# Hybrid layer: latent attention, bidirectional state-space mixing, gated feed-forward network

A Trainium2 kernel in Tile, and a series of changes to it. Each change is traced through the code, then its result is given.

The kernel runs one layer over 256 tokens as a list of jobs, each of which loads one weight block into `raw`, splits it into float32r high and low parts on ScalarE and VectorE, and multiplies it on TensorE into PSUM. In the main loop a job first runs its `sides`, the functions that `at(slot, fn)` placed there, then its `mm`, then its `post` functions and `evac`. Intermediate tiles share slots by tag: 28 of `pg`, 24 of `p1`, and four PSUM banks each for `g` and `s`. Semaphores follow from the accesses that the code makes to each tile, in the order in which it makes them, so a read is covered only if its write was emitted earlier. Attention for a head pair is spread over the jobs after its `QK` job by `att1`, `att2` and `att3`, which leave their output in `oT` for the `w_oa` jobs.

## The inputs

The reference program's inputs, by name, type and shape:

~~~text
x: float32 [1, 256, 2048]
positions: int32 [1, 256]
norm_mix_w: float32 [1, 2048]
w_in: float32 [1, 2048, 15552]
q_norm_w: float32 [1, 512]
w_uq: float32 [1, 512, 3072]
kv_norm_w: float32 [1, 512]
w_ukv: float32 [1, 512, 4096]
w_o_attn: float32 [1, 2048, 2048]
ssd_conv_w: float32 [1, 5, 6144]
ssd_conv_b: float32 [1, 6144]
a_log_fwd: float32 [1, 64]
a_log_bwd: float32 [1, 64]
dt_bias_fwd: float32 [1, 64]
dt_bias_bwd: float32 [1, 64]
ssd_d: float32 [1, 64]
ssd_norm_w: float32 [1, 4096]
w_o_ssd: float32 [1, 4096, 2048]
w_out: float32 [1, 2048, 2048]
norm_ffn_w: float32 [1, 2048]
ffn_w_up: float32 [1, 2048, 11264]
ffn_conv_w: float32 [1, 3, 11264]
ffn_conv_b: float32 [1, 11264]
ffn_w_down: float32 [1, 5632, 2048]
norm_final_w: float32 [2048]
~~~

## The kernel

This version passes the check below.

~~~python
import numpy as np
from contextlib import ExitStack
import concourse.bass as bass
import concourse.tile as tile
from concourse import mybir
from concourse._compat import with_exitstack
F32 = mybir.dt.float32
F32R = mybir.dt.float32r
I32 = mybir.dt.int32
AF = mybir.ActivationFunctionType
ALU = mybir.AluOpType
AX = mybir.AxisListType
P = 128
S = 256
D = 2048
KD = D // P
H_MLA = 16
G = 8
NFF = 44
EPS = 1e-6
QSCALE = (128 + 64) ** -0.5
_VEC = [("nmix", 16), ("qn", 4), ("kvn", 4), ("cw", 240), ("cb", 48), ("dtb", 1), ("alog", 1),
        ("dsk", 32), ("ssdn", 32), ("nffn", 16), ("fcw", 264), ("fcb", 88), ("nfin", 16)]
VOFF, _o = {}, 0
for _n, _k in _VEC:
    VOFF[_n] = _o
    _o += _k
NVEC = _o
C_ID, C_U, C_L, C_PERM, C_INVF, C_SGN = 0, 128, 256, 384, 512, 513
NCONST = 514
class Job:
    def __init__(self, src, nb, mm, evac):
        self.src, self.nb, self.mm, self.evac = src, nb, mm, evac
        self.sides, self.post = [], []
@with_exitstack
def tile_bidir_hybrid_layer(ctx: ExitStack, tc, xT, pos, vec, cst, w_in, w_r, w_v, w_qk, w_oa,
                            w_os, w_out, w_up, w_dn, out, RAWB=3, HB=5, NPG=28, NP1=24):
    nc = tc.nc
    cp = ctx.enter_context(tc.tile_pool(name="cp", bufs=1))
    wp = ctx.enter_context(tc.tile_pool(name="wp", bufs=1))
    pp = ctx.enter_context(tc.tile_pool(name="pp", bufs=1))
    gps = ctx.enter_context(tc.tile_pool(name="gps", bufs=4, space=bass.MemoryType.PSUM))
    sps = ctx.enter_context(tc.tile_pool(name="sps", bufs=4, space=bass.MemoryType.PSUM))
    dr = ctx.enter_context(tc.tile_pool(name="dr", bufs=1, space=bass.MemoryType.DRAM))
    act, dve, pe = nc.scalar, nc.vector, nc.tensor
    def page(shape, dt=F32, name="pg"):
        return pp.tile(shape, dt, tag="pg", bufs=NPG, name=name)
    def p1(shape=(P, S), dt=F32, name="p1"):
        return pp.tile(list(shape), dt, tag="p1", bufs=NP1, name=name)
    def gpsum(shape):
        return gps.tile(shape, F32, tag="g", name="g")
    def spsum(shape):
        return sps.tile(shape, F32, tag="s", name="s")
    def f32(ap):
        return ap.bitcast(F32)
    V = cp.tile([P, NVEC], F32, name="V")
    CT = cp.tile([P, NCONST], F32, name="CT")
    nc.scalar.dma_start(V[:, :16], vec[:, :16])
    xpg = []
    def load_x(q):
        t = page([P, 4, S], name=f"x{q}")
        nc.sync.dma_start(t, xT[:, 4 * q:4 * q + 4, :])
        xpg.append(t)
    ones = cp.tile([P, P], F32, name="ones")
    dve.memset(ones, 1.0)
    epsc = cp.tile([P, 1], F32, name="epsc")
    dve.memset(epsc, EPS)
    def vcol(name, i=0):
        o = VOFF[name] + i
        return V[:, o:o + 1]
    ident, U, L, PERM = (CT[:, o:o + P] for o in (C_ID, C_U, C_L, C_PERM))
    jobs = []
    raws = {}
    halves = []
    def load(i):
        if i >= len(jobs) or i in raws:
            return
        j = jobs[i]
        t = wp.tile([P, 16, P], F32, tag="raw", bufs=RAWB, name="raw")
        raws[i] = t
        if i == 0:
            for h in range(2):
                load_x(2 * h)
                nc.sync.dma_start(t[:, 8 * h:8 * h + 8, :], j.src[:, 8 * h:8 * h + 8, :])
                load_x(2 * h + 1)
        else:
            nc.sync.dma_start(t[:, :j.nb, :], j.src)
    hl = {}
    hptr = [0]
    def split_to(n):
        while hptr[0] < min(n, len(halves)):
            i, h, nb = halves[hptr[0]]
            r = raws[i][:, 8 * h:8 * h + nb, :]
            wh = wp.tile([P, 8, P], F32R, tag="wh", bufs=HB, name="wh")
            wl = wp.tile([P, 8, P], F32R, tag="wl", bufs=HB, name="wl")
            act.activation(wh[:, :nb, :], r, AF.Copy)
            dve.tensor_sub(wl[:, :nb, :], r, f32(wh[:, :nb, :]))
            hl[hptr[0]] = (wh, wl)
            hptr[0] += 1
    def mm3(ps, wH, wL, xH, xL, first, last):
        pe.matmul(ps, lhsT=wH, rhs=xH, start=first, stop=False)
        pe.matmul(ps, lhsT=wH, rhs=xL, start=False, stop=False)
        pe.matmul(ps, lhsT=wL, rhs=xH, start=False, stop=last)
    def dense(src, nb, get, evac, cell=None, k0=0, ktot=None):
        cell = {} if cell is None else cell
        ktot = nb if ktot is None else ktot
        def mm(h, n, wh, wl):
            if k0 == 0 and h == 0:
                cell["ps"] = gpsum([P, S])
            for b in range(n):
                k = k0 + 8 * h + b
                xh, xl = get(k)
                mm3(cell["ps"], wh[:, b, :], wl[:, b, :], xh, xl, k == 0, k == ktot - 1)
        def ev():
            if k0 + nb == ktot:
                evac(cell["ps"])
        j = Job(src, nb, mm, ev)
        jobs.append(j)
        return j
    def token_sums(accs):
        ss = spsum([P, 2])
        for c in range(2):
            for i, a in enumerate(accs):
                pe.matmul(ss[:, c:c + 1], lhsT=a[:, c * P:(c + 1) * P], rhs=ones[:, :1], start=i == 0,
                          stop=i == len(accs) - 1)
        return ss
    def rsqrt_tok(ss, n):
        r = cp.tile([P, 2], F32, tag="rt", bufs=3, name="rtok")
        act.activation(r, ss, AF.Sqrt, scale=1.0 / n, bias=epsc)
        dve.reciprocal(r, r)
        return r
    def spread(r):
        dg = p1((P, 2, P), name="dg")
        ps = spsum([P, S])
        for c in range(2):
            dve.tensor_scalar(dg[:, c, :], ident, r[:, c:c + 1], None, ALU.mult)
            pe.matmul(ps[:, c * P:(c + 1) * P], lhsT=ones, rhs=dg[:, c, :], start=True, stop=True)
        return ps
    def rsqrt_of(accs, n, name):
        ps = spread(rsqrt_tok(token_sums(accs), n))
        r = p1(name=name)
        act.activation(r, ps, AF.Copy)
        return r
    nHL, xHL, r_x = {}, {}, {}
    def emit_xw(q):
        hi, lo = page([P, 4, S], F32R, name="xH"), page([P, 4, S], F32R, name="xL")
        for k in range(4):
            x, w = xpg[q][:, k, :], vcol("nmix", 4 * q + k)
            act.activation(hi[:, k, :], x, AF.Identity, scale=w)
            dve.scalar_tensor_tensor(lo[:, k, :], x, w, f32(hi[:, k, :]), ALU.mult, ALU.subtract)
        xHL[q] = (hi, lo)
    def emit_xsq():
        acc = page([P, 4, S], name="xacc")
        act.activation(acc, xpg[0], AF.Square)
        for q in range(1, 4):
            sq = page([P, 4, S], name="xsq")
            act.activation(sq, xpg[q], AF.Square)
            dve.tensor_add(acc, acc, sq)
        dve.tensor_add(acc[:, 0:2, :], acc[:, 0:2, :], acc[:, 2:4, :])
        r_x["acc"] = acc
    def emit_xr():
        acc = r_x.pop("acc")
        r_x["t"] = rsqrt_tok(token_sums([acc[:, 0, :], acc[:, 1, :]]), D)
        ps = spread(r_x["t"])
        r_x["r"] = p1(name="r_x")
        act.activation(r_x["r"], ps, AF.Copy)
    def emit_n(q):
        hi, lo = page([P, 4, S], F32R, name="nH"), page([P, 4, S], F32R, name="nL")
        for k in range(4):
            x = xpg[q][:, k, :]
            dve.scalar_tensor_tensor(x, x, vcol("nmix", 4 * q + k), r_x["r"], ALU.mult, ALU.mult)
        act.activation(hi, xpg[q], AF.Copy)
        dve.tensor_sub(lo, xpg[q], f32(hi))
        nHL[q] = (hi, lo)
    def getx(k):
        hi, lo = xHL[k // 4]
        return hi[:, k % 4, :], lo[:, k % 4, :]
    def getn(k):
        hi, lo = nHL[k // 4]
        return hi[:, k % 4, :], lo[:, k % 4, :]
    rot = {}
    def emit_rope_tables():
        cosT = rot["c"] = p1(name="cosT")
        sinT = rot["s"] = p1(name="sinT")
        pi_ = p1(dt=I32, name="posi")
        nc.scalar.dma_start(pi_, pos.broadcast_to([P, S]))
        a = p1(name="ang")
        k = p1(name="angk")
        kh = p1(name="angkh")
        dve.tensor_copy(a, pi_)
        dve.tensor_scalar(a, a, CT[:, C_INVF:C_INVF + 1], None, ALU.mult)
        MAGIC = 12582912.0
        dve.tensor_scalar(k, a, float(np.float32(1.0 / (2 * np.pi))), MAGIC, ALU.mult, ALU.add)
        dve.tensor_scalar(k, k, MAGIC, None, ALU.subtract)
        dve.tensor_scalar(kh, k, 1.0 / 2048.0, MAGIC, ALU.mult, ALU.add)
        dve.tensor_scalar(kh, kh, MAGIC, 2048.0, ALU.subtract, ALU.mult)
        dve.tensor_sub(k, k, kh)
        rest = 2 * np.pi
        for bits in (9, 21, 33):
            c = float(np.floor(rest * 2.0 ** bits) / 2.0 ** bits)
            rest -= c
            for t in (kh, k):
                dve.scalar_tensor_tensor(a, t, -c, a, ALU.mult, ALU.add)
        lim = float(np.nextafter(np.float32(np.pi), np.float32(0)))
        dve.tensor_scalar(a, a, lim, -lim, ALU.min, ALU.max)
        act.activation(sinT, a, AF.Sin)
        act.activation(cosT, a, AF.Sin, scale=0.5)
        dve.tensor_mul(cosT, cosT, cosT)
        dve.tensor_scalar(cosT, cosT, -2.0, 1.0, ALU.mult, ALU.add)
        dve.tensor_scalar(sinT, sinT, CT[:, C_SGN:C_SGN + 1], None, ALU.mult)
    def rope(q, oH, oL):
        sw = spsum([P, S])
        pe.matmul(sw, lhsT=PERM, rhs=q, start=True, stop=True)
        t = p1(name="rt")
        dve.tensor_mul(t, sw, rot["s"])
        dve.tensor_mul(q, q, rot["c"])
        dve.tensor_add(t, t, q)
        act.activation(oH, t, AF.Copy)
        dve.tensor_sub(oL, t, f32(oH))
    lat = {}
    def lat_evac(which, m):
        def ev(ps):
            if m == 0:
                lat[which] = page([P, 4, S], name=which)
                lat[which + "s"] = p1(name=which + "s")
            sq = lat[which + "s"] if m == 0 else p1(name="sq1")
            act.activation(lat[which][:, m, :], ps, AF.Copy)
            act.activation(sq, ps, AF.Square)
            if m:
                dve.tensor_add(lat[which + "s"], lat[which + "s"], sq)
        return ev
    def lat_norm(which, wname):
        u = cp.tile([P, 2], F32, tag="rt", bufs=3, name="u")
        dve.tensor_mul(u, token_sums([lat[which + "s"]]), r_x["t"])
        dve.tensor_mul(u, u, r_x["t"])
        v = rsqrt_tok(u, 512)
        dve.tensor_mul(v, v, r_x["t"])
        ps = spread(v)
        r = p1(name="r_" + which)
        act.activation(r, ps, AF.Copy)
        t = lat[which]
        for k in range(4):
            dve.scalar_tensor_tensor(t[:, k, :], t[:, k, :], vcol(wname, k), r, ALU.mult, ALU.mult)
        hi, lo = page([P, 4, S], F32R, name="latH"), page([P, 4, S], F32R, name="latL")
        act.activation(hi, t, AF.Copy)
        dve.tensor_sub(lo, t, f32(hi))
        lat[which + "HL"] = (hi, lo)
    dts = {}
    dtok = p1((P, 2, P), name="dtok")
    acs = p1((P, 2, P), name="acs")
    wsuf = cp.tile([P, 2, 64], F32, name="wsuf")
    nea = cp.tile([P, 1], F32, name="nea")
    acsD = dr.tile([2, P, P], F32, name="acsD")
    def dt_evac(ps):
        v = p1(name="dtv")
        dve.tensor_scalar(v, ps, vcol("dtb"), None, ALU.add)
        dts["v"] = v
    def dt_softplus():
        v = dts["v"]
        act.activation(nea, vcol("alog"), AF.Exp)
        e, t, t2, o = p1(name="e"), p1(name="t"), p1(name="t2"), p1(name="o")
        act.activation(e, v, AF.Abs)
        act.activation(e, e, AF.Exp, scale=-1.0)
        dve.tensor_scalar(t, e, 2.0, None, ALU.add)
        dve.reciprocal(t, t)
        dve.tensor_mul(t, t, e)
        dve.tensor_mul(t2, t, t)
        n = 9
        dve.tensor_scalar(o, t2, 2.0 / (2 * n + 1), 2.0 / (2 * n - 1), ALU.mult, ALU.add)
        for k in range(n - 2, -1, -1):
            dve.tensor_mul(o, o, t2)
            dve.tensor_scalar(o, o, 2.0 / (2 * k + 1), None, ALU.add)
        dve.tensor_mul(o, o, t)
        dve.scalar_tensor_tensor(o, v, 0.0, o, ALU.max, ALU.add)
        dts["dt"] = o
        a = p1(name="a")
        dve.tensor_scalar(a, o, nea, -1.0, ALU.mult, ALU.mult)
        dts["a"] = a
    def dt_tokens():
        ps = spsum([P, 2, S])
        for i, nm in enumerate(("dt", "a")):
            for c in range(2):
                pe.transpose(ps[:, i, c * P:(c + 1) * P], dts[nm][:, c * P:(c + 1) * P], ident)
        at = p1((P, 2, P), name="atok")
        act.activation(dtok, ps[:, 0, :].rearrange("p (c h) -> p c h", c=2), AF.Copy)
        act.activation(at, ps[:, 1, :].rearrange("p (c h) -> p c h", c=2), AF.Copy)
        dts["at"] = at
    def dt_cumsum():
        at = dts["at"]
        ps = spsum([P, 2, P])
        tot = spsum([P, 2, 64])
        for c in range(2):
            pe.matmul(ps[:, c, :64], lhsT=U, rhs=at[:, c, :64], start=True, stop=True)
            pe.matmul(ps[:, c, 64:], lhsT=L, rhs=at[:, c, 64:], start=True, stop=True)
            pe.matmul(tot[:, c, :], lhsT=ones, rhs=at[:, c, 64 * c:64 * c + 64], start=True, stop=True)
        act.activation(acs, ps, AF.Copy)
        w = p1((P, 2, 64), name="w")
        for c in range(2):
            h = slice(64 * c, 64 * c + 64)
            dve.tensor_sub(w[:, c, :], tot[:, c, :], acs[:, c, h])
        act.activation(w, w, AF.Exp)
        for c in range(2):
            h = slice(64 * c, 64 * c + 64)
            dve.tensor_mul(wsuf[:, c, :], w[:, c, :], dtok[:, c, h])
    def dt_rows():
        ps = spsum([P, 2, P])
        for c in range(2):
            pe.transpose(ps[:, c, :], acs[:, c, :], ident)
        row = p1((P, 2, P), name="row")
        act.activation(row, ps, AF.Copy)
        for c in range(2):
            nc.sync.dma_start(acsD[c], row[:, c, :])
    qk, vv, rp, oT = {}, {}, {}, {}
    kr = {}
    def kr_evac(ps):
        t = p1(name="krf")
        act.activation(t, ps, AF.Copy)
        dts["krf"] = t
    def kr_rope():
        kr[0], kr[1] = p1(dt=F32R, name="krH"), p1(dt=F32R, name="krL")
        rope(dts["krf"], kr[0], kr[1])
    def r_job(i):
        hi, lo = lat["qHL"]
        cell = {}
        def mm(h, n, wh, wl):
            ps = gpsum([P, 2, S])
            cell[h] = ps
            for b in range(2):
                for k in range(4):
                    mm3(ps[:, b, :], wh[:, 4 * b + k, :], wl[:, 4 * b + k, :], hi[:, k, :], lo[:, k, :],
                        k == 0, k == 3)
            t = page([P, 2, S], name="rf")
            act.activation(t, ps, AF.Copy)
            cell["f", h] = t
        def ev():
            pass
        def ro():
            for h in range(2):
                t = page([P, 2, 2, S], F32R, name="rp")
                for b in range(2):
                    rope(cell["f", h][:, b, :], t[:, 0, b, :], t[:, 1, b, :])
                rp[2 * i + h] = t
        j = Job(w_r[i], 16, mm, ev)
        jobs.append(j)
        return j, ro
    def v_job(i):
        hi, lo = lat["kvHL"]
        cell = {}
        def mm(h, n, wh, wl):
            if h == 0:
                cell["ps"] = [gpsum([P, 512]), gpsum([P, 512])]
            wH = wh.rearrange("p (k b) m -> p k (b m)", k=2)
            wL = wl.rearrange("p (k b) m -> p k (b m)", k=2)
            for t in range(2):
                ts = slice(t * P, (t + 1) * P)
                for kk in range(2):
                    k = 2 * h + kk
                    ps = cell["ps"][t]
                    pe.matmul(ps, lhsT=hi[:, k, ts], rhs=wH[:, kk, :], start=k == 0, stop=False)
                    pe.matmul(ps, lhsT=hi[:, k, ts], rhs=wL[:, kk, :], start=False, stop=False)
                    pe.matmul(ps, lhsT=lo[:, k, ts], rhs=wH[:, kk, :], start=False, stop=k == 3)
        def ev():
            vh, vl = page([P, 2, 512], F32R, name="vh"), page([P, 2, 512], F32R, name="vl")
            for t in range(2):
                act.activation(vh[:, t, :], cell["ps"][t], AF.Copy)
                dve.tensor_sub(vl[:, t, :], cell["ps"][t], f32(vh[:, t, :]))
            vv[i] = (vh, vl)
        j = Job(w_v[i], 16, mm, ev)
        jobs.append(j)
        return j
    def qk_job(i):
        def mm(h, n, wh, wl):
            hi, lo = lat["qHL" if h == 0 else "kvHL"]
            ps = gpsum([P, 2, S])
            for b in range(2):
                for k in range(4):
                    mm3(ps[:, b, :], wh[:, 4 * b + k, :], wl[:, 4 * b + k, :], hi[:, k, :], lo[:, k, :],
                        k == 0, k == 3)
            t = page([P, 2, 2, S], F32R, name="qk")
            act.activation(t[:, 0], ps, AF.Copy)
            dve.tensor_sub(t[:, 1], ps, f32(t[:, 0]))
            qk[i, h] = t
        j = Job(w_qk[i], 16, mm, lambda: None)
        jobs.append(j)
        return j
    att = {}
    def att1(h):
        q, k = qk[h // 2, 0], qk[h // 2, 1]
        b = h % 2
        r = rp[h // 4]
        rb, ro = (h // 2) % 2, 64 * (h % 2)
        ps = spsum([P, 2, S])
        for c in range(2):
            cs = slice(c * P, (c + 1) * P)
            mm3(ps[:, c, :], q[:, 0, b, cs], q[:, 1, b, cs], k[:, 0, b, :], k[:, 1, b, :], True, False)
            mm3(ps[:, c, :], r[ro:ro + 64, 0, rb, cs], r[ro:ro + 64, 1, rb, cs],
                kr[0][ro:ro + 64, :], kr[1][ro:ro + 64, :], False, True)
        m = cp.tile([P, 6], F32, tag="sm", bufs=4, name="sm")
        dve.tensor_reduce(m[:, 0:2], ps, AX.X, ALU.max)
        dve.tensor_scalar(m[:, 0:2], m[:, 0:2], -QSCALE, None, ALU.mult)
        p = page([P, 2, S], name="p")
        for c in range(2):
            act.activation(p[:, c, :], ps[:, c, :], AF.Exp, bias=m[:, c:c + 1], scale=QSCALE,
                           accum_out=m[:, 2 + c:3 + c])
        dve.reciprocal(m[:, 4:6], m[:, 2:4])
        for c in range(2):
            dve.tensor_scalar(p[:, c, :], p[:, c, :], m[:, 4 + c:5 + c], None, ALU.mult)
        att[h] = p
    def att2(h):
        p = att.pop(h)
        ps = spsum([P, 2, S])
        for kb in range(2):
            for c in range(2):
                pe.transpose(ps[:, kb, c * P:(c + 1) * P], p[:, c, kb * P:(kb + 1) * P], ident)
        t = page([P, 2, 2, S], F32R, name="pT")
        act.activation(t[:, 0], ps, AF.Copy)
        dve.tensor_sub(t[:, 1], ps, f32(t[:, 0]))
        att[h, "T"] = t
    def att3(h):
        t = att.pop((h, "T"))
        vh, vl = vv[h // 4]
        d = slice((h % 4) * P, (h % 4) * P + P)
        ps = spsum([P, S])
        for kb in range(2):
            mm3(ps, vh[:, kb, d], vl[:, kb, d], t[:, 0, kb, :], t[:, 1, kb, :], kb == 0, kb == 1)
        if h % 2 == 0:
            oT[h // 2] = page([P, 2, 2, S], F32R, name="oT")
        o = oT[h // 2]
        act.activation(o[:, 0, h % 2, :], ps, AF.Copy)
        dve.tensor_sub(o[:, 1, h % 2, :], ps, f32(o[:, 0, h % 2, :]))
    def geto(k):
        return oT[k // 2][:, 0, k % 2, :], oT[k // 2][:, 1, k % 2, :]
    ta, ts_ = {}, {}
    def gate_evac(store, m):
        def ev(ps):
            if m % 4 == 0:
                store[m // 4] = page([P, 4, S], name="gate")
            act.activation(store[m // 4][:, m % 4, :], ps, AF.Tanh, scale=0.5)
        return ev
    mixD = dr.tile([4, P, 4, S], F32, name="mixD")
    def oa_evac(m):
        def ev(ps):
            t = ta[m // 4]
            dve.scalar_tensor_tensor(t[:, m % 4, :], t[:, m % 4, :], 1.0, ps, ALU.add, ALU.mult)
            if m % 4 == 3:
                nc.sync.dma_start(mixD[m // 4], t)
        return ev
    class Grp:
        pass
    grp = [Grp() for _ in range(G)]
    ypg = {}
    ssd_ss = {}
    def conv5(ps, cb, o):
        act.activation(o, ps, AF.Identity, scale=vcol("cw", 2 * 48 + cb), bias=vcol("cb", cb))
        for k, a, b in ((0, slice(2, S), slice(0, S - 2)), (1, slice(1, S), slice(0, S - 1)),
                        (3, slice(0, S - 1), slice(1, S)), (4, slice(0, S - 2), slice(2, S))):
            dve.scalar_tensor_tensor(o[:, a], ps[:, b], vcol("cw", k * 48 + cb), o[:, a], ALU.mult, ALU.add)
        act.activation(o, o, AF.Silu)
    def bc_evac(g, which):
        def ev(ps):
            o = p1(name="bcf")
            conv5(ps, (32 if which == "B" else 40) + g, o)
            hi, lo = p1(dt=F32R, name="bcH"), p1(dt=F32R, name="bcL")
            act.activation(hi, o, AF.Copy)
            dve.tensor_sub(lo, o, f32(hi))
            setattr(grp[g], which, (hi, lo))
        return ev
    def x_evac(g, j):
        def ev(ps):
            if j == 0:
                grp[g].x = page([P, 4, S], name="xs")
            conv5(ps, 4 * g + j, grp[g].x[:, j, :])
        return ev
    def z_evac(g, j):
        def ev(ps):
            if j == 0:
                grp[g].z = page([P, 4, S], name="sz")
            act.activation(grp[g].z[:, j, :], ps, AF.Silu)
        return ev
    def ssd_load(g):
        q = grp[g]
        q.F, q.B_ = {}, {}
        for c in range(2):
            for d, st in ((0, q.F), (1, q.B_)):
                st[c] = page([P, 8, P], name="FB")
                r0 = 64 * d + 8 * g
                nc.sync.dma_start(st[c], acsD[c:c + 1, r0:r0 + 8, :].broadcast_to([P, 8, P]))
    def ssd_decay(g, c):
        q = grp[g]
        F, B = q.F[c], q.B_[c]
        if c == 0:
            q.pr = page([P, 4, S], name="pr")
        for hh in range(2):
            hs = slice(64 * hh, 64 * hh + 64)
            act.activation(q.pr[hs, :, c * P:(c + 1) * P], (B if c == 0 else F)[hs, hh::2, :], AF.Exp)
        for h in range(8):
            i = 8 * g + h
            dve.tensor_scalar(F[:, h, :], F[:, h, :], acs[:, c, i:i + 1], None, ALU.subtract)
            dve.scalar_tensor_tensor(F[:, h, :], B[:, h, :], acs[:, c, 64 + i:65 + i], F[:, h, :],
                                     ALU.subtract, ALU.min)
        act.activation(F, F, AF.Exp)
    def ssd_cb(g):
        q = grp[g]
        ps = spsum([P, 2, S])
        for c in range(2):
            cs = slice(c * P, (c + 1) * P)
            mm3(ps[:, c, :], q.B[0][:, cs], q.B[1][:, cs], q.C[0], q.C[1], True, True)
        v = ps.rearrange("p c (d l) -> p (c d) l", d=2)
        q.cU, q.cL, q.cX = p1((P, 2, P), name="cU"), p1((P, 2, P), name="cL"), p1((P, 2, P), name="cX")
        diag = v[:, 0::3, :]
        dve.tensor_tensor(q.cU, diag, U.unsqueeze(1).broadcast_to([P, 2, P]), ALU.mult)
        dve.tensor_tensor(q.cL, diag, L.unsqueeze(1).broadcast_to([P, 2, P]), ALU.mult)
        act.activation(q.cX, v[:, 1:3, :], AF.Copy)
    def ssd_p(g, c):
        q = grp[g]
        B = q.B_[c]
        for h in range(8):
            i = 8 * g + h
            dve.tensor_scalar(B[:, h, :], q.cL[:, c, :], dtok[:, c, 64 + i:65 + i], None, ALU.mult)
            dve.scalar_tensor_tensor(B[:, h, :], q.cU[:, c, :], dtok[:, c, i:i + 1], B[:, h, :],
                                     ALU.mult, ALU.add)
    def ssd_g(g, c):
        q = grp[g]
        dve.tensor_mul(q.F[c], q.F[c], q.B_[c])
    def ssd_xt(g):
        q = grp[g]
        q.xt = page([P, 2, 512], name="xt")
        q.xw = page([P, 2, 512], name="xw")
        for c in range(2):
            ps = spsum([P, 512])
            for j in range(4):
                pe.transpose(ps[:, j * P:(j + 1) * P], q.x[:, j, c * P:(c + 1) * P], ident)
            act.activation(q.xt[:, c, :], ps, AF.Copy)
            dve.tensor_tensor(q.xw[:, c, :].rearrange("p (h d) -> p h d", h=8),
                              ps.rearrange("p (h d) -> p h d", h=8),
                              wsuf[:, c, 8 * g:8 * g + 8].unsqueeze(2).broadcast_to([P, 8, 64]), ALU.mult)
    def ssd_y(g, j0):
        q = grp[g]
        if j0 == 0:
            ypg[g] = page([P, 4, S], name="y")
        px, ps = spsum([P, 2, S]), spsum([P, 2, S])
        for b in range(2):
            j = j0 + b
            js = slice(j * P, (j + 1) * P)
            for c in range(2):
                pe.matmul(px[:, b, c * P:(c + 1) * P], lhsT=q.xw[:, 1 - c, js], rhs=q.cX[:, 1 - c, :],
                          start=True, stop=True)
            for c in range(2):
                for hh in range(2):
                    h = 2 * j + hh
                    pe.matmul(ps[64 * hh:64 * hh + 64, b, c * P:(c + 1) * P],
                              lhsT=q.xt[:, c, h * 64:h * 64 + 64], rhs=q.F[c][:, h, :], start=True, stop=True)
        t = page([P, 2, S], name="yx")
        dve.tensor_mul(t, px, q.pr[:, j0:j0 + 2, :])
        y = ypg[g][:, j0:j0 + 2, :]
        for b in range(2):
            dve.scalar_tensor_tensor(y[:, b, :], q.x[:, j0 + b, :], vcol("dsk", 4 * g + j0 + b), ps[:, b, :],
                                     ALU.mult, ALU.add)
        dve.tensor_add(y, y, t)
    def ssd_fin(g, j0):
        y = ypg[g][:, j0:j0 + 2, :]
        dve.tensor_mul(y, y, grp[g].z[:, j0:j0 + 2, :])
        if g == 0 and j0 == 0:
            ssd_ss["a"] = page([P, 2, S], name="ssacc")
            act.activation(ssd_ss["a"], y, AF.Square)
        else:
            sq = page([P, 2, S], name="sq")
            act.activation(sq, y, AF.Square)
            dve.tensor_add(ssd_ss["a"], ssd_ss["a"], sq)
    yHL = {}
    r_ssd = {}
    def ssd_r():
        r_ssd["r"] = rsqrt_of([ssd_ss["a"][:, b, :] for b in range(2)], 4096, "r_ssd")
    def ssd_split(g):
        for b in range(2):
            t = page([P, 2, 2, S], F32R, name="yHL")
            for j in range(2):
                k = 2 * b + j
                w = vcol("ssdn", 4 * g + k)
                act.activation(t[:, 0, j, :], ypg[g][:, k, :], AF.Identity, scale=w)
                dve.scalar_tensor_tensor(t[:, 1, j, :], ypg[g][:, k, :], w, f32(t[:, 0, j, :]),
                                         ALU.mult, ALU.subtract)
            yHL[2 * g + b] = t
    def gety(k):
        return yHL[k // 2][:, 0, k % 2, :], yHL[k // 2][:, 1, k % 2, :]
    mixS, mHL = {}, {}
    def mix_load(q):
        mixS[q] = page([P, 4, S], name="mixS")
        nc.sync.dma_start(mixS[q], mixD[q])
    def os_evac(m):
        def ev(ps):
            t = ts_[m // 4][:, m % 4, :]
            o = p1(name="ms")
            dve.tensor_mul(o, ps, r_ssd["r"])
            dve.scalar_tensor_tensor(o, t, 1.0, o, ALU.add, ALU.mult)
            dve.tensor_add(o, o, mixS[m // 4][:, m % 4, :])
            if m % 2 == 0:
                mHL[m // 2] = page([P, 2, 2, S], F32R, name="mHL")
            hi, lo = mHL[m // 2][:, 0, m % 2, :], mHL[m // 2][:, 1, m % 2, :]
            act.activation(hi, o, AF.Copy)
            dve.tensor_sub(lo, o, f32(hi))
        return ev
    def getm(k):
        return mHL[k // 2][:, 0, k % 2, :], mHL[k // 2][:, 1, k % 2, :]
    hp, hHL = {}, {}
    ssh = p1(name="ssh")
    def x_load(q):
        hp[q] = page([P, 4, S], name="h")
        nc.sync.dma_start(hp[q], xT[:, 4 * q:4 * q + 4, :])
    def sumsq(acc, v, first):
        if first:
            act.activation(acc, v, AF.Square)
        else:
            sq = p1(name="sqh")
            act.activation(sq, v, AF.Square)
            dve.tensor_add(acc, acc, sq)
    def wo_evac(m):
        def ev(ps):
            h = hp[m // 4][:, m % 4, :]
            dve.scalar_tensor_tensor(h, ps, 0.5, h, ALU.mult, ALU.add)
            if m % 2 == 0:
                hHL[m // 2] = page([P, 2, 2, S], F32R, name="hHL")
            hi, lo = hHL[m // 2][:, 0, m % 2, :], hHL[m // 2][:, 1, m % 2, :]
            w = vcol("nffn", m)
            act.activation(hi, h, AF.Identity, scale=w)
            dve.scalar_tensor_tensor(lo, h, w, f32(hi), ALU.mult, ALU.subtract)
            sumsq(ssh, h, m == 0)
        return ev
    def geth(k):
        return hHL[k // 2][:, 0, k % 2, :], hHL[k // 2][:, 1, k % 2, :]
    r_ffn = {}
    def ffn_r():
        r_ffn["r"] = rsqrt_of([ssh], D, "r_ffn")
    gv, aHL = {}, {}
    def conv3(ps, cb):
        u, o = p1(name="u"), p1(name="uc")
        dve.tensor_mul(u, ps, r_ffn["r"])
        act.activation(o, u, AF.Identity, scale=vcol("fcw", 88 + cb), bias=vcol("fcb", cb))
        for k, a, b in ((0, slice(1, S), slice(0, S - 1)), (2, slice(0, S - 1), slice(1, S))):
            dve.scalar_tensor_tensor(o[:, a], u[:, b], vcol("fcw", k * 88 + cb), o[:, a], ALU.mult, ALU.add)
        return o
    def gate_ev(m):
        def ev(ps):
            o = conv3(ps, m)
            act.activation(o, o, AF.Silu)
            gv[m] = o
        return ev
    def val_ev(m):
        def ev(ps):
            o = conv3(ps, NFF + m)
            dve.tensor_mul(o, o, gv.pop(m))
            if m % 2 == 0:
                aHL[m // 2] = page([P, 2, 2, S], F32R, name="aHL")
            hi, lo = aHL[m // 2][:, 0, m % 2, :], aHL[m // 2][:, 1, m % 2, :]
            act.activation(hi, o, AF.Copy)
            dve.tensor_sub(lo, o, f32(hi))
        return ev
    ssf = p1(name="ssf")
    fin = {}
    def dn_evac(m, last):
        def ev(ps):
            h = hp[m // 4][:, m % 4, :]
            dve.tensor_add(h, h, ps)
            if last:
                if m < 15:
                    sumsq(ssf, h, m == 0)
                else:
                    fin["sq"] = p1(name="sqf")
                    act.activation(fin["sq"], h, AF.Square)
                act.activation(h, h, AF.Identity, scale=vcol("nfin", m))
        return ev
    def final():
        r = spread(rsqrt_tok(token_sums([ssf, fin["sq"]]), D))
        rb = r.unsqueeze(1)
        for q in range(4):
            for k in range(0, 4, 2):
                h = hp[q][:, k:k + 2, :]
                dve.tensor_tensor(h, rb.broadcast_to([P, 2, S]), h, ALU.mult)
                if q == 3 or k:
                    a = k if q == 3 else 0
                    nc.sync.dma_start(out[:, 4 * q + a:4 * q + k + 2, :], hp[q][:, a:k + 2, :])
    win_i = [0]
    def win(evac, get=getn):
        j = dense(w_in[win_i[0]], 16, get, evac)
        win_i[0] += 1
        return j
    late = []
    def at(slot, fn, *a):
        late.append((slot, lambda: fn(*a)))
    for m in range(4):
        win(lat_evac("q", m), getx)
    for m in range(4):
        win(lat_evac("kv", m), getx)
    win(kr_evac)
    win(dt_evac)
    at(1, emit_xsq)
    at(2, emit_xr)
    at(3, emit_rope_tables)
    for q in range(4):
        at(4 + q, emit_n, q)
    at(6, lat_norm, "q", "qn")
    at(10, lat_norm, "kv", "kvn")
    at(10, kr_rope)
    at(24, dt_softplus)
    at(26, dt_tokens)
    at(28, dt_cumsum)
    at(30, dt_rows)
    ga = [0]
    def ga_job():
        win(gate_evac(ta, ga[0]))
        ga[0] += 1
    def defer(maker, src, i):
        cell = {}
        def mm(*a):
            if "j" not in cell:
                n = len(jobs)
                r = maker(i)
                cell["j"] = r
                del jobs[n:]
            j = cell["j"][0] if isinstance(cell["j"], tuple) else cell["j"]
            j.mm(*a)
        def ev():
            j = cell["j"][0] if isinstance(cell["j"], tuple) else cell["j"]
            j.evac()
        jobs.append(Job(src[i], 16, mm, ev))
        return cell
    def R(i):
        s = len(jobs)
        c = defer(r_job, w_r, i)
        at(s + 2, lambda: c["j"][1]())
    def Vj(i):
        defer(v_job, w_v, i)
    def QK(i):
        s = len(jobs)
        defer(qk_job, w_qk, i)
        for b in range(2):
            at(s + 2 + b, att1, 2 * i + b)
            at(s + 3 + b, att2, 2 * i + b)
            at(s + 4 + b, att3, 2 * i + b)
    for it in "g g R0 V0 QK0 g QK1 V1 QK2 g QK3 V2 R1 g QK4 g QK5 V3 QK6 g QK7 g g g g".split():
        if it == "g":
            ga_job()
        elif it[0] == "R":
            R(int(it[1]))
        elif it[0] == "V":
            Vj(int(it[1]))
        else:
            QK(int(it[2]))
    for m in range(16):
        dense(w_oa[m], 16, geto, oa_evac(m))
        if ga[0] < 16:
            ga_job()
    for g in range(G):
        b = len(jobs)
        win(bc_evac(g, "B"))
        win(bc_evac(g, "C"))
        for j in range(4):
            win(x_evac(g, j))
        for j in range(4):
            win(z_evac(g, j))
        at(b - 3, ssd_load, g)
        at(b + 0, ssd_decay, g, 0)
        at(b + 3, ssd_decay, g, 1)
        at(b + 4, ssd_cb, g)
        at(b + 5, ssd_p, g, 0)
        at(b + 6, ssd_g, g, 0)
        at(b + 7, ssd_p, g, 1)
        at(b + 8, ssd_g, g, 1)
        at(b + 8, ssd_xt, g)
        at(b + 10, ssd_y, g, 0)
        at(b + 11, ssd_y, g, 2)
        at(b + 12, ssd_fin, g, 0)
        at(b + 13, ssd_fin, g, 2)
    b = len(jobs)
    for m in range(16):
        win(gate_evac(ts_, m))
    for g in range(G):
        at(b + 5 + g + (1 if g > 5 else 0), ssd_split, g)
    at(b + 6, ssd_r)
    b = len(jobs)
    for m in range(16):
        cell = {}
        dense(w_os[m, 0], 16, gety, os_evac(m), cell, 0, 32)
        dense(w_os[m, 1], 16, gety, os_evac(m), cell, 16, 32)
    for q in range(4):
        at(b + 8 * q - (1 if q else 0), mix_load, q)
    b = len(jobs)
    for m in range(16):
        dense(w_out[m], 16, getm, wo_evac(m))
    for q in range(4):
        at(b + max(4 * q - 2, 0), x_load, q)
    b = len(jobs)
    parts = ((0, 16), (16, 32), (32, 44))
    di = 0
    for pi, (m0, m1) in enumerate(parts):
        for m in range(m0, m1):
            dense(w_up[2 * m], 16, geth, gate_ev(m))
            dense(w_up[2 * m + 1], 16, geth, val_ev(m))
        n = m1 - m0
        for m in range(16):
            dense(w_dn[m][:, m0 * P:m1 * P].rearrange("p (k m) -> p k m", m=P), n,
                  lambda k, m0=m0: (aHL[(m0 + k) // 2][:, 0, k % 2, :], aHL[(m0 + k) // 2][:, 1, k % 2, :]),
                  dn_evac(m, pi == 2))
    jobs[b].post.append(ffn_r)
    assert win_i[0] == w_in.shape[0], (win_i[0], w_in.shape)
    for s, fn in late:
        jobs[s].sides.append(fn)
    base = []
    for i, j in enumerate(jobs):
        base.append(len(halves))
        for h in range((j.nb + 7) // 8):
            halves.append((i, h, min(8, j.nb - 8 * h)))
    load(0)
    nc.sync.dma_start(V[:, 16:], vec[:, 16:])
    nc.sync.dma_start(CT, cst)
    for i in range(1, RAWB):
        load(i)
    warm = spsum([P, P])
    for i in range(13):
        pe.matmul(warm, lhsT=ones, rhs=ones, start=True, stop=True)
    split_to(1)
    for q in range(4):
        emit_xw(q)
        if q == 1:
            split_to(2)
    for i, j in enumerate(jobs):
        load(i + RAWB - 1)
        for fn in j.sides:
            fn()
        for h in range((j.nb + 7) // 8):
            n = base[i] + h
            k = halves[min(n + HB - 1, len(halves) - 1)][0]
            for q in range(i, k + 1):
                load(q)
            split_to(n + HB)
            wh, wl = hl.pop(n)
            j.mm(h, halves[n][2], wh, wl)
        raws.pop(i, None)
        for fn in j.post:
            fn()
        j.evac()
    final()
def _blocks(w, cols):
    w = w[:, cols]
    k, n = w.shape
    return w.reshape(k // P, P, n // P, P).transpose(2, 1, 0, 3)
def _layout(inp):
    a = {}
    x = inp["x"].reshape(S, KD, P)
    a["xT"] = x.transpose(2, 1, 0)
    a["pos"] = inp["positions"].reshape(1, S)
    def cols(v, n):
        return v.reshape(n, P).transpose(1, 0)
    rep = np.repeat(inp["ssd_d"][0], 64)
    a["vec"] = np.concatenate([
        cols(inp["norm_mix_w"][0], 16), cols(inp["q_norm_w"][0], 4), cols(inp["kv_norm_w"][0], 4),
        cols(inp["ssd_conv_w"][0].reshape(-1), 240), cols(inp["ssd_conv_b"][0], 48),
        np.concatenate([inp["dt_bias_fwd"][0], inp["dt_bias_bwd"][0]])[:, None],
        np.concatenate([inp["a_log_fwd"][0], inp["a_log_bwd"][0]])[:, None],
        cols(rep, 32), cols(inp["ssd_norm_w"][0], 32), cols(inp["norm_ffn_w"][0], 16),
        cols(inp["ffn_conv_w"][0].reshape(-1), 264), cols(inp["ffn_conv_b"][0], 88),
        cols(inp["norm_final_w"], 16)], axis=1)
    i = np.arange(P)
    invf = (10000.0 ** (-(i % 32) / 32.0)).astype(np.float32)
    sgn = np.where((i % 64) < 32, -1.0, 1.0).astype(np.float32)
    eye = np.eye(P, dtype=np.float32)
    up = np.triu(np.ones((P, P), np.float32))
    a["cst"] = np.concatenate([eye, up, up.transpose(1, 0), eye[i ^ 32], invf[:, None], sgn[:, None]], axis=1)
    o = np.cumsum([0, 512, 512, 64, 4096, 6144, 64, 64, 2048, 2048])
    r = np.arange
    seq = [r(0, 1024), r(o[2], o[3]), r(o[2], o[3]), r(o[5], o[7])]
    seq.append(r(o[7], o[8]))
    xb = o[4]
    for g in range(G):
        seq += [xb + 4096 + g * P + r(P), xb + 5120 + g * P + r(P), xb + 512 * g + r(512),
                o[3] + 512 * g + r(512)]
    seq.append(r(o[8], o[9]))
    a["w_in"] = _blocks(inp["w_in"][0], np.concatenate(seq))
    uq = inp["w_uq"][0].reshape(4, P, 16, 192)
    ukv = inp["w_ukv"][0].reshape(4, P, 16, 256)
    a["w_r"] = uq[:, :, :, 128:].reshape(4, P, 2, 4, 128).transpose(2, 1, 3, 0, 4).reshape(2, P, 16, P)
    a["w_v"] = ukv[:, :, :, 128:].reshape(4, P, 4, 512).transpose(2, 1, 0, 3).reshape(4, P, 16, P)
    qn = uq[:, :, :, :128].reshape(4, P, 8, 2, 128)
    kn = ukv[:, :, :, :128].reshape(4, P, 8, 2, 128)
    a["w_qk"] = np.concatenate([qn, kn], axis=3).transpose(2, 1, 3, 0, 4).reshape(8, P, 16, P)
    every = r(D)
    a["w_oa"] = _blocks(inp["w_o_attn"][0], every)
    a["w_os"] = _blocks(inp["w_o_ssd"][0], every).reshape(16, P, 2, 16, P).transpose(0, 2, 1, 3, 4)
    a["w_out"] = _blocks(inp["w_out"][0], every)
    up_ = np.stack([r(5632).reshape(NFF, P), 5632 + r(5632).reshape(NFF, P)], axis=1).reshape(-1)
    a["w_up"] = _blocks(inp["ffn_w_up"][0], up_)
    a["w_dn"] = _blocks(inp["ffn_w_down"][0], every).reshape(16, P, NFF * P)
    return a
_NAMES = ["xT", "pos", "vec", "cst", "w_in", "w_r", "w_v", "w_qk", "w_oa", "w_os", "w_out", "w_up", "w_dn"]
def kernel(**inputs):
    import concourse.bacc as _bacc
    from concourse.bass_utils import run_bass_kernel_spmd as _run
    lay = _layout({k: np.asarray(v) for k, v in inputs.items()})
    nc = _bacc.Bacc("TRN2", target_bir_lowering=False, num_devices=1)
    arrays, args = {}, []
    for name in _NAMES:
        a = np.ascontiguousarray(lay[name])
        arrays[f"in_{name}"] = a
        args.append(nc.dram_tensor(f"in_{name}", a.shape, mybir.dt.from_np(a.dtype), kind="ExternalInput").ap())
    args.append(nc.dram_tensor("out_0", (P, KD, S), F32, kind="ExternalOutput").ap())
    with tile.TileContext(nc) as tc:
        tile_bidir_hybrid_layer(tc, *args)
    r = _run(nc, [arrays], core_ids=[0])
    return np.ascontiguousarray(r.results[0]["out_0"].transpose(2, 1, 0)).reshape(1, S, D)
~~~

## The check

Each version is built for the chip and then run in the instruction-level simulator with its race detector on. The run must end, and the outputs must be finite and agree with the reference within bounds. A version can fail by a data race (a PSUM bank conflict among them), a semaphore race, a deadlock, NaN or inf, wrong values, a read of memory that it has not written, or a refusal by the build. The simulator fills memory that was never written with NaN and refuses most reads of bytes that still belong to an earlier tile. Tile gives a tile its slot at its first write; tiles of one tag take their slots in the order in which the code first writes them, while other ready work may be reordered; a deadlock over slots is found when the kernel is built.

## Change 1, to the kernel above

~~~diff
--- before.py
+++ after.py
@@ -118,15 +118,16 @@
         jobs.append(j)
         return j
     def token_sums(accs):
-        ss = spsum([P, 2])
-        for c in range(2):
-            for i, a in enumerate(accs):
-                pe.matmul(ss[:, c:c + 1], lhsT=a[:, c * P:(c + 1) * P], rhs=ones[:, :1], start=i == 0,
+        ss = [spsum([P, 1]), spsum([P, 1])]
+        for i, a in enumerate(accs):
+            for c in range(2):
+                pe.matmul(ss[c], lhsT=a[:, c * P:(c + 1) * P], rhs=ones[:, :1], start=i == 0,
                           stop=i == len(accs) - 1)
         return ss
     def rsqrt_tok(ss, n):
         r = cp.tile([P, 2], F32, tag="rt", bufs=3, name="rtok")
-        act.activation(r, ss, AF.Sqrt, scale=1.0 / n, bias=epsc)
+        for c in range(2):
+            act.activation(r[:, c:c + 1], ss[c], AF.Sqrt, scale=1.0 / n, bias=epsc)
         dve.reciprocal(r, r)
         return r
     def spread(r):
@@ -231,9 +232,11 @@
         return ev
     def lat_norm(which, wname):
         u = cp.tile([P, 2], F32, tag="rt", bufs=3, name="u")
-        dve.tensor_mul(u, token_sums([lat[which + "s"]]), r_x["t"])
+        ss = token_sums([lat[which + "s"]])
+        for c in range(2):
+            dve.tensor_mul(u[:, c:c + 1], ss[c], r_x["t"][:, c:c + 1])
         dve.tensor_mul(u, u, r_x["t"])
-        v = rsqrt_tok(u, 512)
+        v = rsqrt_tok([u[:, c:c + 1] for c in range(2)], 512)
         dve.tensor_mul(v, v, r_x["t"])
         ps = spread(v)
         r = p1(name="r_" + which)
@@ -493,9 +496,9 @@
         for hh in range(2):
             hs = slice(64 * hh, 64 * hh + 64)
             act.activation(q.pr[hs, :, c * P:(c + 1) * P], (B if c == 0 else F)[hs, hh::2, :], AF.Exp)
+        dve.tensor_tensor(F, F, acs[:, c, 8 * g:8 * g + 8].unsqueeze(2).broadcast_to([P, 8, P]), ALU.subtract)
         for h in range(8):
             i = 8 * g + h
-            dve.tensor_scalar(F[:, h, :], F[:, h, :], acs[:, c, i:i + 1], None, ALU.subtract)
             dve.scalar_tensor_tensor(F[:, h, :], B[:, h, :], acs[:, c, 64 + i:65 + i], F[:, h, :],
                                      ALU.subtract, ALU.min)
         act.activation(F, F, AF.Exp)
@@ -516,7 +519,7 @@
         B = q.B_[c]
         for h in range(8):
             i = 8 * g + h
-            dve.tensor_scalar(B[:, h, :], q.cL[:, c, :], dtok[:, c, 64 + i:65 + i], None, ALU.mult)
+            act.activation(B[:, h, :], q.cL[:, c, :], AF.Copy, scale=dtok[:, c, 64 + i:65 + i])
             dve.scalar_tensor_tensor(B[:, h, :], q.cU[:, c, :], dtok[:, c, i:i + 1], B[:, h, :],
                                      ALU.mult, ALU.add)
     def ssd_g(g, c):
@@ -657,6 +660,7 @@
         return ev
     ssf = p1(name="ssf")
     fin = {}
+    fin_t = cp.tile([P, 1], F32, name="fin_t")
     def dn_evac(m, last):
         def ev(ps):
             h = hp[m // 4][:, m % 4, :]
@@ -667,6 +671,8 @@
                 else:
                     fin["sq"] = p1(name="sqf")
                     act.activation(fin["sq"], h, AF.Square)
+                if m == 2:
+                    act.activation(fin_t, epsc, AF.Sqrt)
                 act.activation(h, h, AF.Identity, scale=vcol("nfin", m))
         return ev
     def final():
@@ -694,13 +700,13 @@
     win(kr_evac)
     win(dt_evac)
     at(1, emit_xsq)
-    at(2, emit_xr)
-    at(3, emit_rope_tables)
+    at(3, emit_xr)
     for q in range(4):
         at(4 + q, emit_n, q)
-    at(6, lat_norm, "q", "qn")
+    at(8, lat_norm, "q", "qn")
     at(10, lat_norm, "kv", "kvn")
-    at(10, kr_rope)
+    at(9, emit_rope_tables)
+    at(12, kr_rope)
     at(24, dt_softplus)
     at(26, dt_tokens)
     at(28, dt_cumsum)
@@ -737,7 +743,7 @@
             at(s + 2 + b, att1, 2 * i + b)
             at(s + 3 + b, att2, 2 * i + b)
             at(s + 4 + b, att3, 2 * i + b)
-    for it in "g g R0 V0 QK0 g QK1 V1 QK2 g QK3 V2 R1 g QK4 g QK5 V3 QK6 g QK7 g g g g".split():
+    for it in "g g g R0 V0 QK0 g QK1 V1 QK2 g QK3 V2 R1 g QK4 g QK5 V3 QK6 g QK7 g g g g g".split():
         if it == "g":
             ga_job()
         elif it[0] == "R":
~~~

The change splits the `token_sums` result into two `spsum` tiles, moves part of the work of `ssd_decay` and `ssd_p` to other instructions, adds a `Sqrt` into `fin_t`, and reschedules early steps and gate jobs. Two things are to be checked: whether the two interleaved accumulation groups in `token_sums` stay independent, and whether the new slots and job order keep every write before its reads with `pg` slots sufficient.

`token_sums` starts `ss[0]`, starts `ss[1]`, then adds the next accumulator to each. Both are `spsum` tiles, each padded to its own bank. The Trainium skill (PSUM — Partial Sum Buffer) says that a first matmul clears `has_written` bits only in its output's bank, so neither start disturbs the other sum.

Sides run before their job's matmuls. `emit_xr` at 3 follows `emit_xsq` at 1 and precedes `emit_n` at 4. `lat_norm` at 8 and 10 follows jobs 3 and 7 and precedes `R0`, job 13. `rot`, set at 9, precedes `kr_rope` at 12. `QK7` is job 31, so `att3(15)` runs at 36, before `w_oa` job 37. In `ssd_decay` the one wide subtraction follows the `q.pr` reads of `F`, and in `ssd_p` the `Copy` writes `B[:, h, :]` before the next line reads it.

`ta[1]` now starts at job 20. The peak up to job 24 is at `R1`: 8 `nHL`, 4 latent, 2 `ta`, 1 `rp`, 4 `vv`, 3 `oT`, 2 `qk`, one `pT`, one `p`, 2 `rf`, which is 28. At `QK6` code order asks for 31, but `att3(9)`, `att2(10)` and `att1(11)` first write only PSUM, so they free `pT`, `p`, two `qk` and `rp[2]` in turn. `QK7` is served likewise.

Verdict: it passes the check.

Result: the version passed the check.

## Change 2, to the kernel above

~~~diff
--- before.py
+++ after.py
@@ -118,15 +118,16 @@
         jobs.append(j)
         return j
     def token_sums(accs):
-        ss = spsum([P, 2])
-        for c in range(2):
-            for i, a in enumerate(accs):
-                pe.matmul(ss[:, c:c + 1], lhsT=a[:, c * P:(c + 1) * P], rhs=ones[:, :1], start=i == 0,
+        ss = [spsum([P, 1]), spsum([P, 1])]
+        for i, a in enumerate(accs):
+            for c in range(2):
+                pe.matmul(ss[c], lhsT=a[:, c * P:(c + 1) * P], rhs=ones[:, :1], start=i == 0,
                           stop=i == len(accs) - 1)
         return ss
     def rsqrt_tok(ss, n):
         r = cp.tile([P, 2], F32, tag="rt", bufs=3, name="rtok")
-        act.activation(r, ss, AF.Sqrt, scale=1.0 / n, bias=epsc)
+        for c in range(2):
+            act.activation(r[:, c:c + 1], ss[c], AF.Sqrt, scale=1.0 / n, bias=epsc)
         dve.reciprocal(r, r)
         return r
     def spread(r):
@@ -231,9 +232,11 @@
         return ev
     def lat_norm(which, wname):
         u = cp.tile([P, 2], F32, tag="rt", bufs=3, name="u")
-        dve.tensor_mul(u, token_sums([lat[which + "s"]]), r_x["t"])
+        ss = token_sums([lat[which + "s"]])
+        for c in range(2):
+            dve.tensor_mul(u[:, c:c + 1], ss[c], r_x["t"][:, c:c + 1])
         dve.tensor_mul(u, u, r_x["t"])
-        v = rsqrt_tok(u, 512)
+        v = rsqrt_tok([u[:, c:c + 1] for c in range(2)], 512)
         dve.tensor_mul(v, v, r_x["t"])
         ps = spread(v)
         r = p1(name="r_" + which)
~~~

The change makes `token_sums` return two `[P, 1]` PSUM tiles accumulated in alternation, and makes `rsqrt_tok` and `lat_norm` work on them one column at a time. Two things are to be checked: whether a `start` on one `ss` tile leaves the other tile's open sum intact, and whether every caller hands `rsqrt_tok` a two-entry list within the `s` and `rt` slots available.

For two accumulators `token_sums` issues a start on `ss[0]`, a start on `ss[1]`, then the closing matmul on each. Both tiles come from `spsum`, where a tile is padded to one bank; `sps` and `gps` hold four banks each. The Trainium skill (PSUM — Partial Sum Buffer) states that a first matmul clears `has_written` bits in the one 2 KiB bank that holds its output. The start on `ss[1]` leaves the bits of `ss[0]` set, so its closing matmul adds.

`emit_xr`, `rsqrt_of` and `final` pass on the list that `token_sums` returns. `lat_norm` fills columns 0 and 1 of `u` from `ss[0]` and `ss[1]` and passes `[u[:, c:c + 1] for c in range(2)]`. Both columns of `r` are written before `dve.reciprocal(r, r)`.

The `ps` of `spread` needs `r`, which needs both `ss` tiles read. From these helpers tag `s` thus holds two tiles, then one, of four. In `rt`, the tiles `r_x["t"]`, `u` and `v` live together, three for `bufs=3`, and `u` and `v` end within `lat_norm`.

Verdict: it passes the check.

Result: the version passed the check.

## Change 3, on top of change 1

~~~diff
--- before.py
+++ after.py
@@ -743,7 +743,7 @@
             at(s + 2 + b, att1, 2 * i + b)
             at(s + 3 + b, att2, 2 * i + b)
             at(s + 4 + b, att3, 2 * i + b)
-    for it in "g g g R0 V0 QK0 g QK1 V1 QK2 g QK3 V2 R1 g QK4 g QK5 V3 QK6 g QK7 g g g g g".split():
+    for it in "g g g R0 V0 QK0 g QK1 V1 QK2 g QK3 V2 R1 g QK4 g QK5 V3 QK6 g QK7 g g g".split():
         if it == "g":
             ga_job()
         elif it[0] == "R":
~~~

The change removes two of the five gate jobs that follow `QK7`, so the loop over `w_oa` emits them between its own jobs instead. Two things are to be checked: whether `ta[m // 4]` holds gate `m` before `oa_evac(m)` reads it, and whether `att3(15)`, placed five slots after `QK7`, has written its half of `oT[7]` before the first `w_oa` job reads it through `geto`.

Three gate jobs stand before `R0`, one each follows `QK0`, `QK2`, `R1`, `QK4` and `QK6`, and three follow `QK7`: gates 0 to 10. The `w_oa` loop then emits gate 11 after its job 0, gate 12 after its job 1, up to gate 15 after its job 4. `oa_evac(m)` with `m` of 11 or more comes well after gate `m`, so `ta` holds.

Ten jobs precede the list, which puts `QK7` at job 31, its three gates at 32 to 34, and the first `w_oa` job at 35. `at(s + 4 + b, att3, 2 * i + b)` places `att3(14)` at slot 35 and `att3(15)` at slot 36. At 35 `att3(14)` creates `oT[7]` and writes only its index 0 half.

Job 35 then runs its matmuls over `k` from 0 to 15. `geto(15)` returns first `oT[7][:, 0, 1, :]`, bytes 1024 to 2047 of a `pg` slot that nothing has yet written for `oT[7]`. Those bytes still belong to the earlier page in that slot, and `att3(15)` writes them one job too late.

Verdict: it reads memory that it has not written, or goes out of bounds.

Result: the version read memory that it had not written, or went out of bounds.

~~~text
RuntimeError: Attempt to read data for sbuf tensor oT_3186 (id: 368) accessed memory that's potentially conflicting with
  - p_2913 (line 47, id: 344)
~~~

## Change 4, on top of change 2

~~~diff
--- before.py
+++ after.py
@@ -740,7 +740,7 @@
             at(s + 2 + b, att1, 2 * i + b)
             at(s + 3 + b, att2, 2 * i + b)
             at(s + 4 + b, att3, 2 * i + b)
-    for it in "g g R0 V0 QK0 g QK1 V1 QK2 g QK3 V2 R1 g QK4 g QK5 V3 QK6 g QK7 g g g g".split():
+    for it in "g g g R0 V0 QK0 g QK1 V1 QK2 g QK3 V2 R1 g QK4 g QK5 V3 QK6 g QK7 g g g".split():
         if it == "g":
             ga_job()
         elif it[0] == "R":
~~~

The change moves one gate job from the run after `QK7` to the run before `R0`, leaving three gate jobs between `QK7` and the first `w_oa` job. Two things are to be checked: whether all of `oT[7]`, including the half from `att3(15)`, is written before that job reads it through `geto`, and whether the `pg` slots suffice with `ta[1]` first written one gate job sooner.

The ten `win` jobs take indices 0 to 9. The list then has three gates at 10 to 12 and `R0` at 13, which moves `QK7` from job 30 to job 31. Three gates follow at 32 to 34, and the first `w_oa` job is 35. From `s` = 31, `att3(14)` is placed at slot 35 and `att3(15)` at slot 36.

At slot 35 `att3(14)` makes `oT[7]` and writes its index 0 half. The matmuls of job 35 then call `geto(15)`, which returns `oT[7][:, 0, 1, :]` and `oT[7][:, 1, 1, :]`. Only `att3(15)` writes these, one job later. The first of them covers bytes of a `pg` slot that still belong to the page that held it before, so the read is of memory that `oT[7]` has not written.

Gate 4 now follows `QK2`, so `ta[1]` is live at `R1`. There 8 `nHL`, 4 latent, 2 `ta`, 1 `rp`, 4 `vv`, 3 `oT`, 2 `qk`, one `pT`, one `p` and 2 `rf` make 28, exactly `NPG`. At `QK6` code order asks for 31, but `att3(9)`, `att2(10)` and `att1(11)` first write only PSUM, so they free `pT`, `p`, two `qk` and `rp[2]` in turn. The slots suffice; the early read breaks the kernel.

Verdict: it reads memory that it has not written, or goes out of bounds.

Result: the version read memory that it had not written, or went out of bounds.

~~~text
RuntimeError: Attempt to read data for sbuf tensor oT_3185 (id: 367) accessed memory that's potentially conflicting with
  - p_2912 (line 47, id: 343)
~~~
